# A change to a kernel

A Trainium2 kernel in raw Bass. Each change is traced through the code before it is run; then its result is given, and at the end why.

## The inputs

From the reference program:

~~~python
D_MODEL = 1024
BATCH = 1
SEQ = 2048
DEPTH = 1
DEC_BATCH = 8
DEC_SEQ = 16
PAST_LEN = 256
CHUNK = 64
LEFT_CHUNKS = 8
LEFT_CONTEXT = LEFT_CHUNKS * CHUNK
MIX_WIDTH = D_MODEL
HEAD_DIM = 64
ATT_WIDTH = MIX_WIDTH // 2
RWKV_WIDTH = MIX_WIDTH - ATT_WIDTH
ATT_HEADS = ATT_WIDTH // HEAD_DIM
RWKV_HEADS = RWKV_WIDTH // HEAD_DIM
MAX_REL_DIST = 128
DECAY_LORA = 64
ICLR_LORA = 64
RMS_EPS = 1e-6
GN_EPS = 64e-5
ATT_COLS = 4 * ATT_WIDTH
RWKV_SHIFT_COLS = 3 * RWKV_WIDTH + DECAY_LORA + ICLR_LORA
IN_COLS = ATT_COLS + RWKV_SHIFT_COLS + RWKV_WIDTH
kernel_name = 'hymba_chunkattn_rwkv7_stream_step'
F32 = jnp.float32
_drawn_inputs = setup_inputs
def setup_inputs(seed: int = 0) -> dict:
    key = jax.random.key(seed)
    ks = jax.random.split(key, 24)
    n = lambda i, shape: jax.random.normal(ks[i], shape, F32)
    win = min(LEFT_CONTEXT, PAST_LEN)
    return {
        'x_prompt': n(0, (BATCH, SEQ, D_MODEL)),
        'x_sample': n(1, (DEC_BATCH, DEC_SEQ, D_MODEL)),
        'cache_attn_k': n(2, (DEPTH, DEC_BATCH, ATT_HEADS, win, HEAD_DIM)),
        'cache_attn_v': n(3, (DEPTH, DEC_BATCH, ATT_HEADS, win, HEAD_DIM)),
        'state_rwkv_wkv': 0.1 * n(4, (DEPTH, DEC_BATCH, RWKV_HEADS, HEAD_DIM, HEAD_DIM)),
        'state_rwkv_shift': n(5, (DEPTH, DEC_BATCH, 1, RWKV_SHIFT_COLS)),
        'norm_gain': 1.0 + 0.05 * n(6, (DEPTH, D_MODEL)),
        'w_in': n(7, (DEPTH, D_MODEL, IN_COLS)) * D_MODEL ** -0.5,
        'q_norm_gain': 1.0 + 0.05 * n(8, (DEPTH, HEAD_DIM)),
        'k_norm_gain': 1.0 + 0.05 * n(9, (DEPTH, HEAD_DIM)),
        'rel_pos_bias': 0.1 * n(10, (DEPTH, ATT_HEADS, 2 * MAX_REL_DIST + 1)),
        'shift_mix': jax.random.uniform(ks[11], (DEPTH, RWKV_SHIFT_COLS), F32),
        'decay_base': jax.random.uniform(ks[12], (DEPTH, RWKV_WIDTH), F32, -6.0, -1.0),
        'decay_lora_up': 0.1 * n(13, (DEPTH, DECAY_LORA, RWKV_WIDTH)),
        'iclr_base': 0.1 * n(14, (DEPTH, RWKV_WIDTH)),
        'iclr_lora_up': n(15, (DEPTH, ICLR_LORA, RWKV_WIDTH)) * ICLR_LORA ** -0.5,
        'key_remove_scale': 0.85 + 0.05 * n(16, (DEPTH, RWKV_WIDTH)),
        'key_iclr_scale': 1.0 + 0.05 * n(17, (DEPTH, RWKV_WIDTH)),
        'bonus_scale': 0.1 * n(18, (DEPTH, RWKV_HEADS, HEAD_DIM)),
        'out_norm_gain': 1.0 + 0.05 * n(19, (DEPTH, RWKV_WIDTH)),
        'out_norm_bias': 0.01 * n(20, (DEPTH, RWKV_WIDTH)),
        'w_out': n(21, (DEPTH, MIX_WIDTH, D_MODEL)) * MIX_WIDTH ** -0.5,
    }
def setup_inputs(seed=0):
    import zlib
    import numpy as np
    out = dict(_drawn_inputs(seed))
    spreads = {}
    factors = {'q_norm_gain': 8.0, 'rel_pos_bias': 8.0, 'out_norm_gain': 3.085, 'out_norm_bias': 23.124}
    for name, (base, spread) in spreads.items():
        noise = np.random.default_rng([zlib.crc32(name.encode()), seed]).standard_normal(out[name].shape)
        drawn = base * np.exp(spread * noise) if base else spread * noise
        out[name] = __import__('jax').numpy.asarray(drawn.astype(out[name].dtype))
    for name, factor in factors.items():
        out[name] = (out[name] * factor).astype(out[name].dtype)
    return out
~~~

## The kernel

This version passes the check below. Parts that the changes do not touch are left out, as marked.

~~~python
import math
from contextlib import ExitStack
import concourse.bass as bass
from concourse import mybir
F32 = mybir.dt.float32
F32R = mybir.dt.float32r
ACT = mybir.ActivationFunctionType
ALU = mybir.AluOpType
AX_X = mybir.AxisListType.X
P = 128
D = 1024
KT = D // P
# ... lines 13 to 16 left out
TILES = 16
DEC = TILES
# ... lines 19 to 55 left out
SIZES = (4, 4, 3, 3, 3)
# ... lines 57 to 61 left out
        blocks, values = [(g, c, None) for c in range(XS_TILES)], [(g, None, a) for a in range(n)]
        at = 5 if g == 0 else 0
        units += blocks[:at]
        for i in range(n):
            units += [blocks[at + i], values[i]]
        units += blocks[at + n:]
    return units
SHIFT_UNITS = shift_units()
def shift_stores(j, before):
    return sum(q % 2 == j for q, (g, c, a) in enumerate(SHIFT_UNITS[:before]) if c is not None)
class Shared:
    def __init__(self, nc, ctx):
        self.nc = nc
        self.base = (nc.sbuf_base + 31) // 32 * 32
        ctx.enter_context(nc.sbuf_tensor("slab", [P, SHARED_W], F32))
        def sem(name):
            return ctx.enter_context(nc.semaphore("n_" + name))
# ... lines 79 to 84 stand in the diff
        self.out_w_loaded, self.out_w_hi, self.out_w_lo = [sem(f"out_w_loaded{i}") for i in range(4)], sem("out_w_hi"), sem("out_w_lo")
        self.g_loaded, self.o_loaded = [[sem(f"{n}{i}") for i in range(2)] for n in ("g_loaded", "o_loaded")]
        self.z_first_hi, self.z_first_lo = sem("z_first_hi"), sem("z_first_lo")
        self.silu_ready, self.z_ready = sem("silu_ready"), sem("z_ready")
        self.k_stored, self.v_stored, self.new_stored, self.att_stored = (sem(n + "_stored") for n in ("k", "v", "new", "att"))
        self.v_stored_by_token = sem("v_stored_by_token")
        self.xs_stored, self.shift_stored = [sem(f"xs_stored{i}") for i in range(2)], sem("shift_stored")
        self.o_stored, self.wkv_stored, self.y_stored = sem("o_stored"), sem("wkv_stored"), [sem(f"y_stored{i}") for i in range(2)]
        self.raw = [self.place(f"raw{i}", [P, KT, P], AT_RAW + i * D) for i in range(2)]
        self.shift_x = self.place("shift_x", [P, 4, KT, P], AT_XT)
        self.shift_w_first = [self.place("shift_w_" + n, [P, SHIFT_W0, KT, P], AT_W + i * SHIFT_W0 * D, F32R) for i, n in enumerate(("hi", "lo"))]
        self.shift_x_first = [self.place("shift_x_" + n, [P, KT, GT, P], AT_X + (2 * i + 1) * GT * D, F32R) for i, n in enumerate(("hi", "lo"))]
        self.xs = [self.place(f"xs{i}", [P, XS_TILES, P], w) for i, w in enumerate((AT_XS0, AT_XS1))]
        self.consts, self.params = self.place("consts", [P, CONST_W], AT_CONSTS), self.place("params", [P, PARAMS_W], AT_PARAMS)
        self.gate_w = [self.place("gate_w_" + n, [P, 2, KT, AW], AT_X + i * KT * D, F32R) for i, n in enumerate(("hi", "lo"))]
        self.gate_x = [self.place("gate_x_" + n, [P, KT, P], AT_GATE_X + i * D, F32R) for i, n in enumerate(("hi", "lo"))]
        self.out_w = [self.place("out_w_" + n, [P, KT, D], AT_X + i * KT * D, F32R) for i, n in enumerate(("hi", "lo"))]
# ... lines 102 to 108 left out
def attention_phase(nc, io, shared):
    with ExitStack() as ctx:
# ... lines 111 to 113 left out
        def sem(name):
            held.append(ctx.enter_context(nc.semaphore("a_" + name)))
            return held[-1]
        def bank(name, n=1):
            return ctx.enter_context(nc.psum_tensor("a_ps_" + name, [P, n * 512], F32))
        QKV = 3 * AW
# ... lines 120 to 143 left out
        w_raw = [words[:, i * QKV:(i + 1) * QKV] for words, n in ((stage, 3), (kT_words, 2), (v_words, 2)) for i in range(n)]
        RAWS = len(w_raw)
# ... lines 146 to 156 left out
        consts_loaded, bias_loaded, bias_less, bias_ready = sem("consts_loaded"), sem("bias_loaded"), sem("bias_less"), sem("bias_ready")
# ... lines 158 to 163 left out
        x_hi_ready, x_lo_ready = sem("x_hi_ready"), sem("x_lo_ready")
# ... lines 165 to 173 left out
        k_stored, v_stored, new_stored = shared.k_stored, shared.v_stored, shared.new_stored
# ... lines 175 to 184 left out
        def _(sp):
# ... lines 186 to 198 left out
            def load_w(k):
                wait(sp, w_lo_ready, k - RAWS + 1)
                sp.dma_start(w_raw[k % RAWS], io["w_in"][0, k * P:(k + 1) * P, 0:QKV]).then_inc(w_loaded[k % RAWS], 16)
# ... lines 202 to 204 left out
            def store_kv(t):
# ... lines 206 to 210 left out
                sp.dma_start(io["v_prompt_new"][0, 0, :, rows, :].rearrange("h s d -> s h d"),
                             v[:, t % RING, :].rearrange("p (h d) -> p h d", h=H)).then_inc(v_stored, 16)
# ... lines 213 to 215 left out
            def load_for_projection():
                sp.wait_ge(xT_stored, 16 * (TILES + 1))
                sp.dma_start(shared.raw[0][:].rearrange("p k n -> p (k n)"), io["w_shift"][0]).then_inc(shared.shift_w_loaded[0], 16)
                sp.wait_ge(x_sumsq, DEC + 1)
                sp.wait_ge(proj_ready, 3 * TILES)
# ... lines 221 to 224 left out
            sp.dma_start(consts[:], io["att_consts"]).then_inc(consts_loaded, 16)
# ... lines 226 to 246 left out
            for t in range(TILES):
# ... lines 248 to 269 left out
            store_o(TILES - 2)
            store_o(TILES - 1)
        @block.gpsimd
        def _(pool):
# ... lines 274 to 278 left out
            def split_lo(n):
                pool.wait_ge(x_hi_ready, n + 1)
                wait(pool, proj_ready, 3 * (n - 1))
                nc.gpsimd.tensor_tensor(x_lo[n % 2][:], xT[n % 3][:], x_hi[n % 2][:].bitcast(F32), ALU.subtract).then_inc(x_lo_ready, 1)
            def norm_x(n):
                pool.wait_ge(row_loaded, 16 * (n + 1))
                pool.wait_ge(x_lo_ready, n + 1)
# ... lines 286 to 297 left out
            pool.wait_ge(x_lo_ready, 1)
            split_lo(1)
            pool.wait_ge(consts_loaded, 16)
# ... lines 301 to 311 left out
            for t in range(TILES):
# ... lines 313 to 321 left out
        def _(act):
# ... lines 323 to 337 left out
            def split_w(k):
                act.wait_ge(w_loaded[k % RAWS], 16 * (k // RAWS + 1))
                nc.scalar.activation(w_hi[:, k, :], w_raw[k % RAWS], ACT.Copy, scale=gainT[:, k:k + 1]).then_inc(w_hi_ready, 1)
# ... lines 341 to 403 left out
            act.wait_ge(consts_loaded, 16)
# ... lines 405 to 418 left out
            for t in range(TILES):
# ... lines 420 to 455 left out
            read_pT(TILES - 1, NP - 1)
            for k in range(2, 4):
                split_shift_x(k)
            read_oT(TILES - 1)
        @block.vector
        def _(dve):
            def split_lo():
                dve.wait_ge(x_hi_ready, 1)
                nc.vector.tensor_tensor(x_lo[0][:], xT[0][:], x_hi[0][:].bitcast(F32), ALU.subtract).then_inc(x_lo_ready, 1)
            def split_w(k):
                dve.wait_ge(w_hi_ready, k + 1)
                nc.vector.scalar_tensor_tensor(out=w_lo[:, k, :], in0=w_raw[k % RAWS], scalar=gainT[:, k:k + 1], in1=w_hi[:, k, :].bitcast(F32),
# ... lines 468 to 513 left out
            dve.wait_ge(consts_loaded, 16)
# ... lines 515 to 520 left out
            for t in range(TILES):
# ... lines 522 to 534 left out
            normalise(TILES - 2)
            invert(TILES - 1)
            for k in range(4):
                split_shift_x(k)
            normalise(TILES - 1)
        @block.tensor
        def _(pe):
            def first_projection():
                pe.wait_ge(x_hi_ready, 1)
                pe.wait_ge(x_lo_ready, 1)
# ... lines 545 to 552 left out
            def projection(n):
                for g in range(3):
                    for k in range(KT):
                        for i, (a, w) in enumerate(((x_hi, w_hi), (x_hi, w_lo), (x_lo, w_hi))):
                            if k == 0 and i == 0:
                                if g == 0:
                                    pe.wait_ge(x_hi_ready, n + 1)
                                    pe.wait_ge(x_lo_ready, n + 1)
# ... lines 561 to 596 left out
            def turn_probs(t, c):
# ... lines 598 to 604 left out
                pe.wait_ge(new_biased, min(s + 2, NP * TILES))
# ... lines 606 to 621 left out
            def turn_o(t):
                pe.wait_ge(oT_ready, t + 1)
                pe.wait_ge(qkT_ready, min(2 * (t + 2), 2 * DEC) + 2)
                wait(pe, out_ready, t if t == TILES - 1 else 0)
# ... lines 626 to 637 left out
            for t in range(TILES):
# ... lines 639 to 663 left out
            weigh_values(TILES - 1, 2)
            turn_o(TILES - 2)
            turn_probs(TILES - 1, 3)
            weigh_values(TILES - 1, 3)
            turn_o(TILES - 1)
# ... lines 669 to 697 left out
def rwkv_projection_phase(nc, io, shared):
    with ExitStack() as ctx:
# ... lines 700 to 702 left out
        def sem(name):
            held.append(ctx.enter_context(nc.semaphore("j_" + name)))
            return held[-1]
# ... lines 706 to 722 left out
        w_raw, xT = shared.raw, shared.shift_x
        x_hi, x_lo = ([shared.shift_x_first[m], at(f"x_{n}1", [P, KT, GT, P], AT_X + 2 * m * GT * D, F32R)] for m, n in enumerate(("hi", "lo")))
        (gate_hi, gate_lo), (gate_x_hi, gate_x_lo) = shared.gate_w, shared.gate_x
        xs_first, r_consts, r_params = shared.xs, shared.consts, shared.params
# ... lines 727 to 733 left out
        x_hi_ready, x_lo_ready = shared.shift_x_hi, shared.shift_x_lo
# ... lines 735 to 737 left out
        v_copied, v_less, v_shared, v_mixed, v_stored = sem("v_copied"), sem("v_less"), sem("v_shared"), sem("v_mixed"), shared.v_stored_by_token
        GROUPS = len(SIZES) - 1
# ... lines 740 to 745 left out
        def prompt_cols(g):
            return (SIZES[g] - (g == GROUPS)) * P
# ... lines 748 to 768 left out
        def kept(eng):
            eng.wait_ge(shared.k_stored, 16 * 4)
            eng.wait_ge(shared.v_stored, 16 * 4)
            eng.wait_ge(shared.new_stored, 16 * 4)
        @block.sync
        def _(sp):
            def load_w(b):
                sp.dma_start(w_raw[b % 2][:].rearrange("p k n -> p (k n)"), io["w_shift"][W_ORDER[b]]).then_inc(w_loaded[b % 2], 16)
# ... lines 777 to 780 left out
            def load_gate_w(i):
                wait(sp, shared.gate_w_lo, i)
                sp.dma_start(w_raw[0][:].rearrange("p k n -> p (k n)"), io["w_gate"][i]).then_inc(shared.gate_w_loaded[i % 2], 16)
# ... lines 784 to 796 left out
            def store_v(t):
                sp.wait_ge(v_mixed, t + 1)
                for n in range(2):
                    tokens = slice(n * CH, (n + 1) * CH)
                    rows = v_raw[t % 2][tokens].rearrange("l (c g d) -> l c g d", g=2, d=HD)
                    for g in range(2):
                        sp.dma_start(io["v_tok"][t, g * CH:(g + 1) * CH, n * PAIRS * HD:(n + 1) * PAIRS * HD].rearrange("l (c d) -> l c d", d=HD),
                                     rows[:, :, g, :]).then_inc(v_stored, 16)
            sp.dma_start(shift_in[:], io["shift_in"]).then_inc(mix_loaded, 16)
            sp.wait_ge(v_zero, 1)
            sp.dma_start(io["v_raw"][0:1, :], v_prev[0:1, :]).then_inc(v_set_up, 16)
            sp.dma_start(io["v_raw_sample"][:, 0, :], io["shift_v"][1:1 + NS, :]).then_inc(v_set_up, 16)
            for b in range(2, SHIFT_TILES):
                sp.wait_ge(w_lo_ready, b - 1)
                if b == 6:
                    sp.wait_ge(shared.att_stored, 16 * TILES)
                load_w(b)
                if b == 3:
                    sp.wait_ge(x_lo_ready, KT)
                    load_x(1)
            sp.dma_start(v_share[:], io["shift_v"][0:1, :].broadcast_to([P, AW])).then_inc(mix_loaded, 16)
            for g in range(GROUPS + 1):
                for q, m, c, a, j, i in units(g):
                    if g == GROUPS and c == 0:
                        load_gate_w(1)
# ... lines 822 to 839 stand in the diff
                    sp.wait_ge(x_lo_ready, KT * (g + 2))
                    if g + 2 <= GROUPS:
                        load_x(g + 2)
                    if g == 1:
                        load_gate_w(0)
                        sp.dma_start(w_raw[1][:], io["xT"][0]).then_inc(shared.gate_x_loaded[0], 16)
                    if g == GROUPS - 1:
                        for j in range(2):
                            sp.wait_ge(stored[j], 16 * shift_stores(j, first_unit[1]))
                        load_xs(0)
            for j in range(2):
                sp.wait_ge(parted[j], mixes(len(SHIFT_UNITS) + j))
            sp.dma_start(io["shift_new"], last_cols[:]).then_inc(last_stored, 16)
            sp.wait_ge(v_raw_stored, 16 * (DEC + 1))
            sp.dma_start(io["shift_v_new"][0:1, :], io["v_raw"][TILES * P:TILES * P + 1, :]).then_inc(last_stored, 16)
            sp.dma_start(io["shift_v_new"][1:1 + NS, :], io["v_raw_sample"][:, SL, :]).then_inc(last_stored, 16)
        @block.gpsimd
# ... lines 857 to 875 left out
        def _(act):
            def split_w(b):
                act.wait_ge(w_loaded[b % 2], 16 * (b // 2 + 1))
                nc.scalar.activation(w_hi[W_ORDER[b]], w_raw[b % 2][:], ACT.Copy).then_inc(w_hi_ready, 1)
# ... lines 880 to 893 left out
            def split_gate_w(i):
                if i == 0:
                    for j in range(2):
                        act.wait_ge(projected[j], done(GROUPS - 1, j))
                act.wait_ge(shared.gate_w_loaded[i % 2], 16 * (i // 2 + 1))
                nc.scalar.activation(gate_hi[:, 0, 2 * i:2 * i + 2, :], w_raw[0][:].rearrange("p k n -> p (k n)").rearrange("p (k n) -> p k n", k=2),
                                     ACT.Copy).then_inc(shared.gate_w_hi, 1)
            def split_gate_x():
                act.wait_ge(shared.gate_x_loaded[0], 16)
                nc.scalar.activation(gate_x_hi[:], w_raw[1][:], ACT.Copy).then_inc(shared.gate_x_hi, 2)
# ... lines 904 to 910 left out
            for g in range(GROUPS + 1):
                for q, m, c, a, j, i in units(g):
# ... lines 913 to 916 left out
                    if a is not None:
                        t = tile_of(g, a)
                        if g == 0:
                            act.wait_ge(x_lo_ready, KT + 4 * (t % 2) + 4)
                        wait(act, v_stored, 64 * (t - 1))
                        nc.scalar.activation(v_raw[t % 2], ps[j][:], ACT.Copy).then_inc(v_copied, 1)
                    else:
# ... lines 924 to 933 left out
                        if g == GROUPS:
# ... lines 935 to 941 left out
                    if g < GROUPS:
                        for k in splits(g, m):
                            split_x(g + 1, k)
                    if g == GROUPS and m in GATE_AT:
                        split_gate_w(GATE_AT.index(m))
                    if g == GROUPS and m == 2:
# ... lines 948 to 950 left out
        def _(dve):
            def split_w(b):
                dve.wait_ge(w_hi_ready, b + 1)
                nc.vector.tensor_tensor(w_lo[W_ORDER[b]], w_raw[b % 2][:], w_hi[W_ORDER[b]].bitcast(F32), ALU.subtract).then_inc(w_lo_ready, 1)
            def split_x(g, k):
                n, hi = tiles_of(g), x_hi[g % 2]
                dve.wait_ge(x_hi_ready, KT * g + k + 1)
                nc.vector.tensor_tensor(x_lo[g % 2][:, k, 0:n, :], xT[:, 0:n, k, :], hi[:, k, 0:n, :].bitcast(F32),
                                        ALU.subtract).then_inc(x_lo_ready, 1)
            def split_gate_w(i):
                dve.wait_ge(shared.gate_w_hi, i + 1)
                nc.vector.tensor_tensor(gate_lo[:, 0, 2 * i:2 * i + 2, :], w_raw[0][:].rearrange("p k n -> p (k n)").rearrange("p (k n) -> p k n", k=2),
                                        gate_hi[:, 0, 2 * i:2 * i + 2, :].bitcast(F32), ALU.subtract).then_inc(shared.gate_w_lo, 1)
            def split_gate_x():
                dve.wait_ge(shared.gate_x_hi, 2)
                nc.vector.tensor_tensor(gate_x_lo[:], w_raw[1][:], gate_x_hi[:].bitcast(F32), ALU.subtract).then_inc(shared.gate_x_lo, 2)
# ... lines 967 to 971 left out
            for g in range(GROUPS + 1):
                for q, m, c, a, j, i in units(g):
# ... lines 974 to 976 left out
                    if c is not None:
# ... lines 978 to 982 left out
                        if g == GROUPS:
# ... lines 984 to 986 left out
                    if g < GROUPS:
                        for k in splits(g, m):
                            split_x(g + 1, k)
                    if g == GROUPS and m in GATE_AT:
                        split_gate_w(GATE_AT.index(m))
                    if g == GROUPS and m == 2:
                        split_gate_x()
        @block.tensor
        def _(pe):
            for g in range(GROUPS + 1):
                n = tiles_of(g)
                for q, m, c, a, j, i in units(g):
# ... lines 999 to 1005 left out
                    for k in range(KT):
                        if m == 0:
                            pe.wait_ge(x_lo_ready, KT * g + k + 1)
# ... lines 1009 to 1021 left out
    while any(a is not None for a in at):
        i = min((a, i) for i, a in enumerate(at) if a is not None)[1]
        at[i] = next(runs[i], None)
def rwkv_phase(nc, io, shared):
    with ExitStack() as ctx:
# ... lines 1027 to 1029 left out
        def sem(name):
            held.append(ctx.enter_context(nc.semaphore("r_" + name)))
            return held[-1]
# ... lines 1033 to 1124 left out
        params_loaded, xs_loaded, states_loaded = shared.params_loaded, shared.xs_loaded, sem("states_loaded")
        r_loaded, v_loaded = sems2("r_loaded"), sems2("v_loaded")
        gate_w_loaded, gate_x_loaded, gate_written, gate_copied = shared.gate_w_loaded, shared.gate_x_loaded, sem("gate_written"), sem("gate_copied")
        gate_stored, w_hi_ready, w_lo_ready, x_hi_ready, x_lo_ready = sems2("gate_stored"), shared.gate_w_hi, shared.gate_w_lo, shared.gate_x_hi, shared.gate_x_lo
# ... lines 1129 to 1167 left out
            return None
        def free_bank(t, name):
            earlier = job_before(t, name)
            if earlier:
                nc.tensor.wait_ge(job_read[earlier[0]], earlier[1] + 1)
            return ps_job[place(name)[0]], job_written[name]
        def written(eng, t, name):
            eng.wait_ge(job_written[name], t + 1)
            return ps_job[place(name)[0]], job_read[name]
        def was_written(eng, t, name):
            wait(eng, job_written[name], t)
        def was_read(eng, t, name):
            eng.wait_ge(job_read[name], t + 1)
        def need(eng, t, *names):
            for n in names:
                eng.wait_ge(ready[n], t + 1)
# ... lines 1184 to 1192 stand in the diff
        def out_bank(j):
            return ps_job[0] if j else ps_gate
        gate_blocks = [(j, slice(k, k + 2)) for j in range(2) for k in range(0, KT, 2)]
        def gate_block(ap):
            return ap.rearrange("p k n -> p (k n)").rearrange("p (k n) -> p k n", k=2)
        XS_STORES = [shift_stores(j, len(SHIFT_UNITS)) for j in range(2)]
        def nothing(t, u, mode):
            return iter(())
        def mode_of(t):
            return "s" if t == DEC else "p"
        AHEAD = 1
        LAST_TAIL = 34
        def later(run, by):
            for key in run:
                yield key + by
        def tiles(eng, front, back, mix=nothing, tail=nothing, gates=nothing, first_gates=nothing, out=nothing):
# ... lines 1209 to 1231 left out
        def arrived(eng, t, u):
            eng.wait_ge(xs_loaded[u], 8 * t + 16 - 8 * u)
        def v_arrived(eng, t, u):
            eng.wait_ge(v_loaded[u], 48 * (t // 2 + 1))
        def r_arrived(eng, t, u):
            wait(eng, r_loaded[u], 8 * t - 8 * u)
        ctx.callback(clear_semaphores, nc, held)
        block = ctx.enter_context(nc.Block())
        @block.sync
        def _(sp):
            def load_xs(t, u, part, loaded):
                sp.dma_start(xs[u][:, part, :], io["xs_T"][part, :, t * P:(t + 1) * P].rearrange("c p n -> p c n")).then_inc(loaded[u], 16)
            def load_gate_w(i):
                sp.dma_start(x_raw[i % 2][:].rearrange("p k n -> p (k n)"), io["w_gate"][i]).then_inc(gate_w_loaded[i % 2], 16)
            def load_gate_x(t):
                sp.dma_start(x_raw[t % 2][:], io["xT"][t]).then_inc(gate_x_loaded[t % 2], 16)
# ... lines 1248 to 1255 stand in the diff
            load_gate_w(last_w)
            sp.wait_ge(w_lo_ready, last_w + 1)
            load_gate_x(1)
            sp.dma_start(states[:], io["state_in"]).then_inc(states_loaded, 16)
            def store_gates(t, j):
                sp.wait_ge(gate_copied, 2 * t + 1 + j)
                sp.dma_start(io["gates"][t * P:(t + 1) * P, j * AW:(j + 1) * AW], gate_out[j][:]).then_inc(gate_stored[j], 16)
# ... lines 1263 to 1269 stand in the diff
            def load_go(n, gate_loaded, att_loaded):
                rows, b = slice(n * P, (n + 1) * P), n % 2
                sp.dma_start(z_gate[b][:].rearrange("p g n -> p (g n)"), io["gates"][rows, :]).then_inc(gate_loaded, 16)
                sp.dma_start(z_att[b][:, 0, :], io["o_att"][rows, :]).then_inc(att_loaded, 16)
                sp.dma_start(z_att[b][:, 1, :], io["o_rwkv"][rows, :]).then_inc(att_loaded, 16)
            def load_x_half(n, j):
                sp.dma_start(gate_out[j][:], rows_of(io["x_prompt"], D)[n * P:(n + 1) * P, OUT_X[j]]).then_inc(x_half_loaded[j], 16)
            def store_y(n, j):
                sp.wait_ge(y_added, 2 * n + j + 1)
                sp.dma_start(rows_of(io["y_prompt"], D)[n * P:(n + 1) * P, OUT_X[j]], gate_out[j][:]).then_inc(y_stored[j], 16)
            def first_out():
                for name in ("B1", "K1", "bonus", "kk_sum"):
                    was_written(sp, DEC + 1, name)
                for j in range(2):
                    sp.wait_ge(gate_stored[j], 16 * 4)
                sp.wait_ge(o_stored, 64 * 4)
                load_go(0, go_loaded[0], go_loaded[0])
            def gates(t, u, mode):
                if t == DEC:
                    yield 0.5
                    sp.wait_ge(x_lo_ready, 2 * (DEC + 1))
                    load_out_w(0)
                    load_out_w(1)
                for j in range(2):
# ... lines 1294 to 1298 left out
                    if j == 0 and t < DEC:
                        sp.wait_ge(x_lo_ready, 2 * t)
# ... lines 1301 to 1332 left out
            def front(t, u, mode):
# ... lines 1334 to 1336 left out
                sp.wait_ge(shared.v_stored_by_token, 64 * (TILES + 1))
# ... lines 1338 to 1347 left out
            def back(t, u, mode):
                if mode == "s":
                    yield 20
                    sp.wait_ge(state_ready, NCH * TILES)
                    sp.dma_start(io["wkv_prompt_new"], state[:]).then_inc(stored, 16)
                    for n in range(NCH):
                        yield 45 + n
                        sp.wait_ge(dec_state, n + 1)
                        now = slice(n * NB, (n + 1) * NB)
                        sp.dma_start(io["wkv_sample_new"][:, :, now, :].rearrange("p c b d -> p c (b d)"),
                                     states[:, :, now, :].rearrange("p c b d -> p c (b d)")).then_inc(stored, 16)
            tiles(sp, front, back, mix, tail, gates, first_gates, out)
            for j in range(2):
                sp.wait_ge(gate_stored[j], 16 * (TILES + 1))
            sp.wait_ge(o_stored, 64 * TILES)
        @block.gpsimd
        def _(pool):
            nc.gpsimd.memset(g_run[:], 1.0).then_inc(set_up, 1)
# ... lines 1366 to 1374 stand in the diff
                past(pool, t, "kk_hi", "kk_sq", "kk_n")
                nc.gpsimd.tensor_tensor(c4(kk[:]), xs[u][:, 4:8], spread(param("key_remove_scale"), P), ALU.mult).then_inc(ready["kk"], 1)
                yield 21.6
                need(pool, t, "kk", "acc")
                past(pool, t, "kk_lo")
                nc.gpsimd.tensor_tensor(kk_sq[:], kk[:], kk[:], ALU.mult).then_inc(ready["kk_sq"], 1)
            def front(t, u, mode):
                yield 0
                need(pool, t, "fac")
                past(pool, t, "kt", "rkr")
                nc.gpsimd.tensor_tensor(c4(kmod[:]), xs[u][:, 4:8], c4(fac[:]), ALU.mult).then_inc(ready["kmod"], 1)
                yield 2
                was_written(pool, t, "bonus")
                r_arrived(pool, t, u)
                nc.gpsimd.tensor_tensor(c4(rk[:]), xs[u][:, 0:4], spread(param("bonus_scale"), P), ALU.mult).then_inc(ready["rk"], 1)
                yield 3
                need(pool, t, "rk", "kmod")
                nc.gpsimd.tensor_tensor(rk[:], rk[:], kmod[:], ALU.mult).then_inc(ready["rkr"], 1)
                yield 7
                need(pool, t, "kk_n")
# ... lines 1395 to 1400 stand in the diff
            def back(t, u, mode):
                if mode == "s":
                    streams = const("stream_of").rearrange("p (o b q) -> p o b q", o=1, q=1).broadcast_to([P, PAIRS, NB, HD])
                    def of_streams(x, n):
                        return x[:, units_of(n), :].rearrange("p m (o d) -> p m o d", o=1).broadcast_to([P, PAIRS, NB, HD])
                    for n in range(NCH):
                        yield (17, 28.2)[n]
                        pool.wait_ge(z_ready, LP * (t - 1) + LP)
                        wait(pool, dec_written, n)
                        v_arrived(pool, t, u)
                        nc.gpsimd.tensor_tensor(v_of, of_streams(v_swap[u], n), streams, ALU.mult).then_inc(v_masked, 1)
                        if n == 1:
                            yield 30
                            was_read(pool, t, "bonus")
                            nc.gpsimd.tensor_tensor(w_mat, v_tok[u][:], spread(bonus[u][:], HD), ALU.mult).then_inc(ready["v_bonus"], 1)
                            need(pool, t, "v_bonus")
# ... lines 1417 to 1446 left out
            def split_x(t):
                for i in range(2):
                    ks = slice(4 * i, 4 * i + 4)
                    pool.wait_ge(x_hi_ready, 2 * t + i + 1)
                    nc.gpsimd.tensor_tensor(x_lo[:, ks, :], x_raw[t % 2][:, ks, :], x_hi[:, ks, :].bitcast(F32), ALU.subtract).then_inc(x_lo_ready, 1)
# ... lines 1452 to 1463 left out
        def _(act):
# ... lines 1465 to 1551 left out
                act.wait_ge(gate_written, 2 * t + 1 + j)
                wait(act, gate_stored[j], 16 * t)
                nc.scalar.activation(gate_out[j][:], ps_gate[:], ACT.Copy).then_inc(gate_copied, 1)
            def gates(t, u, mode):
                for j in range(2):
                    yield (12.4, 32.5)[j]
                    copy_gates(t, j)
                if t < DEC:
                    yield 32.6
                    split_x(t + 1)
            def first_gates(t, u, mode):
                for i in range(4 + 2 * t, 6 + 2 * t):
                    yield GATE_W_AT[t][i % 2]
                    j, ks = gate_blocks[i]
                    act.wait_ge(gate_w_loaded[i % 2], 16 * (i // 2 + 1))
                    nc.scalar.activation(w_hi[:, j, ks, :], gate_block(x_raw[i % 2][:]), ACT.Copy).then_inc(w_hi_ready, 1)
                    if i == 6:
# ... lines 1569 to 1575 stand in the diff
                act.wait_ge(loaded, 48 if loaded is go_loaded[n % 2] else 16)
                nc.scalar.activation(z_gate[n % 2][:], z_gate[n % 2][:], ACT.Silu).then_inc(opened, 1)
            def out(t, u, mode):
                def split_w(k):
                    if k == 0:
                        act.wait_ge(gate_written, 2 * (DEC + 1))
                    act.wait_ge(shared.out_w_loaded[k % 4], 16 * (k // 4 + 1))
                    nc.scalar.activation(out_hi[:, k, :], out_raw[k % 4][:].rearrange("p k n -> p (k n)"), ACT.Copy).then_inc(shared.out_w_hi, 1)
                def round_z(n, i):
                    act.wait_ge(z_turned, 2 * n + i + 1)
                    nc.scalar.activation(z_hi[n][:, 4 * i:4 * i + 4, :].rearrange("p k n -> p (k n)"), ps_job[i][:], ACT.Copy).then_inc(z_hi_ready, 1)
                yield 0.2
                split_w(0)
                open_gates(0, go_loaded[0], z_opened)
                split_w(1)
                yield 3.3
                for i in range(2):
# ... lines 1593 to 1601 left out
                for i in range(2):
                    round_z(1, i)
                yield 22
                for n in range(2):
                    open_gates(2 + n, shared.g_loaded[n], shared.silu_ready)
                act.preload_act_table_set(ACT_TABLES)
                for i in range(2):
                    yield 31.6 + 2 * i
                    act.wait_ge(y_summed, 2)
                    act.wait_ge(z_turned, 5 + i)
                    nc.scalar.activation(x_hi[:, 4 * i:4 * i + 4, :].rearrange("p k n -> p (k n)"), ps_job[1][:], ACT.Copy).then_inc(shared.z_first_hi, 1)
                for j in range(2):
                    yield 50 + j
                    act.wait_ge(y_added, 2 + j + 1)
                    act.dma_start(rows_of(io["y_prompt"], D)[P:2 * P, OUT_X[j]], gate_out[j][:]).then_inc(y_stored[j], 16)
            tiles(act, front, back, mix, tail, gates, first_gates, out)
# ... lines 1618 to 1623 stand in the diff
                was_read(dve, t, "decay")
                past(dve, t, "g_run", "inv_g")
                nc.vector.tensor_tensor_scan(acc[:], const("run", mode), sig[:], 0.0, ALU.mult, ALU.add).then_inc(ready["acc"], 1)
                yield 21
                was_read(dve, t, "iclr")
                past(dve, t, "kmod")
                for c in range(PAIRS):
                    last = nc.vector.tensor_scalar(fac[:, pair_cols(c)], a_gate[:, pair_cols(c)], param("key_iclr_scale")[:, c:c + 1],
                                                   kiclr_rest[:, c:c + 1], ALU.mult, ALU.add)
                last.then_inc(ready["fac"], 1)
                yield 23
                need(dve, t, "kk_hi", "kk_sq")
                was_written(dve, t, "kk_sum")
                nc.vector.tensor_tensor(kk_lo[:], kk_sq[:], kk_hi[:].bitcast(F32), ALU.subtract).then_inc(ready["kk_lo"], 1)
                yield 32.45
                ps, read = written(dve, t, "kk_sum")
# ... lines 1640 to 1744 left out
            def tail(t, u, mode):
# ... lines 1746 to 1760 left out
                    nc.vector.tensor_tensor(halves[0], halves[1], gain, ALU.mult).then_inc(ready["y_gained"], 1)
                yield 7.7
                need(dve, t, "y_sq")
                nc.vector.tensor_reduce(y_var, heads(y_sq[:]), AX_X, ALU.add).then_inc(ready["y_var"], 1)
                if mode == "s":
                    yield 8.8
                    need(dve, t, "y_rstd", "y_gained", "y_sq")
                    nc.vector.tensor_tensor(heads(y_tok[:]), rhs[:], spread(y_rstd, HD), ALU.mult).then_inc(ready["y_scaled"], 1)
                    need(dve, t, "y_scaled")
                    dve.wait_ge(ready["y_based"], TILES + 1)
                    nc.vector.tensor_tensor(y_tok[:], y_tok[:], w_temp[:], ALU.add).then_inc(ready["out"], 1)
            def first_gates(t, u, mode):
                for i in range(4 + 2 * t, 6 + 2 * t):
                    yield GATE_W_AT[t][i % 2] + 1
                    j, ks = gate_blocks[i]
                    dve.wait_ge(w_hi_ready, i + 1)
# ... lines 1777 to 1783 stand in the diff
                dve.wait_ge(y_summed, 2 * n + j + 1)
                dve.wait_ge(x_half_loaded[j], 16 * (n + 1))
                nc.vector.tensor_tensor(gate_out[j][:], gate_out[j][:], out_bank(j)[:], ALU.add).then_inc(y_added, 1)
            def out(t, u, mode):
                def split_w(k):
                    dve.wait_ge(shared.out_w_hi, k + 1)
                    nc.vector.tensor_tensor(out_lo[:, k, :], out_raw[k % 4][:].rearrange("p k n -> p (k n)"), out_hi[:, k, :].bitcast(F32),
                                            ALU.subtract).then_inc(shared.out_w_lo, 1)
                def gate(n, out, opened, done):
                    dve.wait_ge(opened, n % 2 + 1)
                    nc.vector.tensor_tensor(out[:], z_att[n % 2][:], z_gate[n % 2][:], ALU.mult).then_inc(done, 1)
                def split_z(n, i):
                    dve.wait_ge(z_hi_ready, 2 * n + i + 1)
                    nc.vector.tensor_tensor(z_lo[n][:, 4 * i:4 * i + 4, :].rearrange("p k n -> p (k n)"), ps_job[i][:],
                                            z_hi[n][:, 4 * i:4 * i + 4, :].rearrange("p k n -> p (k n)").bitcast(F32), ALU.subtract).then_inc(z_lo_ready, 1)
                yield 1.3
# ... lines 1800 to 1829 left out
            tiles(dve, front, back, mix, tail, first_gates=first_gates, out=out)
            add_x(1, 1)
        @block.tensor
        def _(pe):
            all_units = [(n, c) for n in range(NCH) for c in range(PAIRS)]
            def turn_two(t, name, src, name_swap, src_swap):
                ps, done = free_bank(t, name)
                ps_swap, done_swap = free_bank(t, name_swap)
                for n, c in all_units:
                    for g in range(2):
                        last = nc.tensor.matmul(ps[half(g), cols(n, c)], src[half(g), c, chunk(n)], ident[half(g), half(g)],
                                                start=True, stop=True)
                    for g in range(2):
                        last_swap = nc.tensor.matmul(ps_swap[half(1 - g), cols(n, c)], src_swap[half(g), c, chunk(n)], ident[half(g), half(g)],
                                                     start=True, stop=True)
                last.then_inc(done, 1)
                last_swap.then_inc(done_swap, 1)
# ... lines 1847 to 1853 stand in the diff
                ps_i, done_i = free_bank(t, "iclr")
                for c in range(PAIRS):
                    last_d = nc.tensor.matmul(ps_d[:, pair_cols(c)], lora_w[0:HD, pair_cols(c)], th[:], start=True, stop=True)
                    last_i = nc.tensor.matmul(ps_i[:, pair_cols(c)], lora_w[HD:P, pair_cols(c)], xs[u][HD:P, CT - 1, :], start=True, stop=True)
                last_d.then_inc(done_d, 1)
                last_i.then_inc(done_i, 1)
                yield 30.05
                pe.wait_ge(head_sums_ready, 1)
                need(pe, t, "kk_hi", "kk_lo")
                ps, done = free_bank(t, "kk_sum")
                nc.tensor.matmul(ps[:], head_sums[:], kk_hi[:], start=True, stop=False)
# ... lines 1865 to 1870 stand in the diff
                    for g in range(2):
                        last = nc.tensor.matmul(ps[half(g), 2 * unit(n, c):2 * unit(n, c) + 2], c4(rk[:])[half(g), c, chunk(n)],
                                                const("head_ones")[half(g), g * HD:g * HD + 2], start=True, stop=True)
                last.then_inc(done, 1)
                yield 21.8
                need(pe, t, "kt", "bt")
                turn_two(t, "b_tok", c4(bt[:]), "k_tok", c4(kt[:]))
                need(pe, t, "ahat", "rhat")
                for n in range(NCH):
                    yield GRAM_AT[n]
                    ps_b, done_b = free_bank(t, f"B{n}")
                    ps_k, done_k = free_bank(t, f"K{n}")
                    for c in range(PAIRS):
                        for g in range(2):
                            last_b = nc.tensor.matmul(ps_b[half(g), pair_cols(c)], c4(bt[:])[half(g), c, chunk(n)],
                                                      ar[u][half(g), c, n].rearrange("p k l -> p (k l)"), start=True, stop=True)
# ... lines 1887 to 1891 left out
            def back(t, u, mode):
# ... lines 1893 to 1948 left out
                def solve(n):
                    for c in range(PAIRS):
                        if n == 0:
                            value(0, 1, c, ps_rhs)
                        elif mode == "p":
# ... lines 1954 to 2020 left out
            def gate_products(t, j, b):
                for i in range(4 * b, 4 * b + 4):
                    k, m = divmod(i, 3)
                    if i == 0:
                        pe.wait_ge(x_lo_ready, 2 * t + 1)
                        wait(pe, gate_copied, 2 * t + j)
                    if i == 12:
                        pe.wait_ge(x_lo_ready, 2 * t + 2)
# ... lines 2029 to 2039 left out
            def first_gates(t, u, mode):
                for b, key in FIRST_GATES[t]:
# ... lines 2042 to 2093 left out
def output_phase(nc, io, shared):
    with ExitStack() as ctx:
        def sb(name, shape, dt=F32):
            return ctx.enter_context(nc.sbuf_tensor("o_" + name, shape, dt))
        def sem(name):
            return ctx.enter_context(nc.semaphore("o_" + name))
# ... lines 2100 to 2144 left out
        def _(sp):
            def load_go(n):
# ... lines 2147 to 2149 left out
                if n == LAST:
                    sp.wait_ge(shared.o_stored, 64 * (TILES + 1))
# ... lines 2152 to 2203 left out
            sp.wait_ge(shared.v_stored, 16 * 4)
# ... lines 2205 to 2373 left out
_OUTS = [("y_prompt", (1, TILES * P, D)), ("y_sample", (NS, SL, D)),
# ... lines 2375 to 2378 left out
_SCRATCH = [("xT", (TILES + 1, P, KT, P)), ("rstd", (TILES + 1, P)), ("o_att", ((TILES + 1) * P, AW)), ("o_rwkv", ((TILES + 1) * P, AW)),
            ("gates", ((TILES + 1) * P, D)), ("xs_T", (XS_TILES, P, (TILES + 1) * P)),
            ("v_raw", (1 + TILES * P, AW)), ("v_raw_sample", (NS, 1 + SL, AW)), ("v_tok", (TILES + 1, P, AW)), ("qT_new", (P, PAIRS, P)), ("kT_new", (P, PAIRS, P)), ("v_new", (P, AW)), ("k_new", (P, AW))]
def program(nc, io):
    with ExitStack() as ctx:
        shared = Shared(nc, ctx)
# ... lines 2385 to 2388 left out
def laid_out(inputs):
# ... lines 2390 to 2398 left out
    out = {"params": [by_channel(n) for n in ("decay_base", "iclr_base", "key_remove_scale", "key_iclr_scale")],
           "w_shift": blocks(w[:, 4 * AW:4 * AW + SHIFT_COLS], P),
           "w_gate": np.concatenate([g.reshape(KT // 2, 2, P, AW).transpose(0, 2, 1, 3).reshape(KT // 2, P, 2 * AW) for g in gate_cols]),
# ... lines 2402 to 2415 left out
    out["x_T"] = x.reshape(TILES + 1, P, KT, P).transpose(0, 3, 2, 1)
# ... lines 2417 to 2424 left out
    out["shape_consts"] = np.concatenate(list(shape_constants().values()), 1)
# ... lines 2426 to 2442 left out
    arrays, io = {}, {}
# ... lines 2444 to 2446 left out
        io[name] = nc.dram_tensor(f"in_{name}", a.shape, F32, kind="ExternalInput").ap()
    for name, a in laid_out({n: _np.asarray(a) for n, a in inputs.items()}).items():
        arrays[f"in_{name}"] = a
        io[name] = nc.dram_tensor(f"in_{name}", a.shape, F32, kind="ExternalInput").ap()
    for name, shape in _OUTS:
        io[name] = nc.dram_tensor(f"out_{name}", shape, F32, kind="ExternalOutput").ap()
    for name, shape in _SCRATCH:
        io[name] = nc.dram_tensor(f"scratch_{name}", shape, F32, kind="Internal").ap()
# ... lines 2455 to 2457 left out
~~~

## The check

Each version is built for the chip and then run in the instruction-level simulator with its race detector on. The run must end, and the outputs must be finite and agree with the reference within bounds. A version can fail by a data race, a semaphore race, a deadlock, NaN or inf, wrong values, a read of memory that it has not written, or a refusal by the build. The simulator fills memory that was never written with NaN and refuses most reads of bytes that still belong to an earlier tile.

## Change 1, to the kernel above

~~~diff
--- before.py
+++ after.py
@@ -79,6 +79,7 @@
         self.shift_w_hi, self.shift_w_lo, self.shift_x_hi, self.shift_x_lo = (sem("shift_" + n) for n in ("w_hi", "w_lo", "x_hi", "x_lo"))
         self.shift_w_loaded, self.shift_x_loaded = [sem(f"shift_w_loaded{i}") for i in range(2)], sem("shift_x_loaded")
         self.xs_loaded, self.params_loaded = [sem(f"xs_loaded{i}") for i in range(2)], sem("params_loaded")
+        self.consts_loaded = sem("consts_loaded")
         self.gate_w_loaded, self.gate_x_loaded = [[sem(f"{n}{i}") for i in range(2)] for n in ("gate_w_loaded", "gate_x_loaded")]
         self.gate_w_hi, self.gate_w_lo = sem("gate_w_hi"), sem("gate_w_lo")
         self.gate_x_hi, self.gate_x_lo = sem("gate_x_hi"), sem("gate_x_lo")
@@ -822,18 +823,25 @@
                     if g == GROUPS and c == 1:
                         sp.wait_ge(projected[j], i + 1)
                         load_xs(1)
+                        store_v(TILES - 2)
                     if a is not None:
                         t = tile_of(g, a)
                         turn_rows(t)
-                        store_v(t)
-                        if t == DEC:
-                            sp.wait_ge(v_stored, 64 * (DEC + 1))
-                            sp.dma_start(r_consts[:], io["shape_consts"]).then_inc(shared.params_loaded, 16)
+                        if g < GROUPS:
+                            store_v(t)
+                        elif a == 1:
+                            load_gate_w(2)
+                            store_v(t)
                     if g == GROUPS and c == 4:
                         sp.wait_ge(projected[j], i + 1)
                         sp.dma_start(r_params[:], io["params"]).then_inc(shared.params_loaded, 16)
-                    if g == GROUPS and c in (2, 3, 5):
-                        load_gate_w({2: 2, 3: 3, 5: 4}[c])
+                        load_gate_w(3)
+                        store_v(DEC)
+                        sp.wait_ge(shared.gate_x_lo, 2)
+                        sp.dma_start(w_raw[1][:].rearrange("p k n -> p (k n)"), io["w_gate"][5]).then_inc(shared.gate_w_loaded[1], 16)
+                        load_gate_w(4)
+                        sp.wait_ge(v_stored, 64 * (DEC + 1))
+                        sp.dma_start(r_consts[:], io["shape_consts"]).then_inc(shared.consts_loaded, 16)
                 if g == 0:
                     sp.wait_ge(w_lo_ready, SHIFT_TILES)
                 if g < GROUPS:
@@ -1184,9 +1192,9 @@
         def past(eng, t, *names):
             for n in names:
                 wait(eng, ready[n], t)
-        FIRST_GATES = ([(0, 10), (1, 17), (2, 18), (3, 19), (4, 33)],
-                       [(5, 10), (6, 10.5), (7, 12), (8, 13), (9, 19), (10, 20), (11, 21)])
-        GATE_W_AT = ((22.5, 24), (10.2, 14.5))
+        FIRST_GATES = ([(0, 10), (1, 17), (2, 18), (3, 19), (4, 29)],
+                       [(5, 10), (6, 10.5), (7, 12), (8, 13), (9, 24.5), (10, 27), (11, 28.5)])
+        GATE_W_AT = ((13, 14), (10.2, 14.5))
         OUT_AT = (6.4, 8.4, 10.4, 12, 13, 14, 15, 16, 17, 18, 19, 20, 22, 24, 25, 25.5, 28.5, 30, 33, 34, 36, 37, 38, 39)
         NEXT_TURN_AT = (17, 19)
         OUT_X = tuple(slice(j * 512, (j + 1) * 512) for j in range(2))
@@ -1248,8 +1256,6 @@
             last_w = len(gate_blocks) - 1
             for j in range(2):
                 sp.wait_ge(shared.xs_stored[j], 16 * XS_STORES[j])
-            sp.wait_ge(x_lo_ready, 2)
-            load_gate_w(last_w - 2)
             sp.wait_ge(w_lo_ready, last_w - 2)
             load_gate_w(last_w - 1)
             sp.wait_ge(w_lo_ready, last_w - 1)
@@ -1263,7 +1269,7 @@
             def first_gates(t, u, mode):
                 if t == 1:
                     for j in range(2):
-                        yield (12, 24)[j]
+                        yield (12, 30)[j]
                         store_gates(0, j)
             def load_out_w(k):
                 sp.dma_start(out_raw[k % 4][:].rearrange("p k n -> p (k n)"), io["w_out"][0, k * P:(k + 1) * P, :]).then_inc(shared.out_w_loaded[k % 4], 16)
@@ -1366,9 +1372,10 @@
             nc.gpsimd.memset(state[:], 0.0).then_inc(set_up, 1)
             nc.gpsimd.memset(gn_eps, GN_EPS).then_inc(set_up, 1)
             nc.gpsimd.memset(ln_back, 8 * 0.6931471805599453).then_inc(set_up, 1)
-            pool.wait_ge(params_loaded, 32)
+            pool.wait_ge(params_loaded, 16)
             nc.gpsimd.tensor_scalar(kiclr_rest[:], param("key_iclr_scale"), -1.0, 1.0, ALU.mult, ALU.add).then_inc(set_up, 1)
             pool.wait_ge(set_up, 5)
+            consts_loaded = shared.consts_loaded
             def mix(t, u, mode):
                 yield 16.4
                 arrived(pool, t, u)
@@ -1395,6 +1402,7 @@
                 past(pool, t, "bt")
                 nc.gpsimd.tensor_tensor(bmul[:], kk_n[:], a_gate[:], ALU.mult).then_inc(ready["bmul"], 1)
                 yield 30.3
+                pool.wait_ge(consts_loaded, 16)
                 was_read(pool, t, "B0")
                 was_read(pool, t, "B1")
                 nc.gpsimd.tensor_tensor(bm[u][:, :, 0, :], bm[u][:, :, 0, :], repeated(const("eye"), UNITS), ALU.add).then_inc(ready["a_eye"], 1)
@@ -1569,7 +1577,7 @@
                         yield 11
                         copy_gates(0, 0)
                 if t == 1:
-                    yield 23
+                    yield 28.9
                     copy_gates(0, 1)
                     split_x(1)
             def open_gates(n, loaded, opened):
@@ -1618,6 +1626,7 @@
         @block.vector
         def _(dve):
             dve.wait_ge(set_up, 5)
+            dve.wait_ge(shared.consts_loaded, 16)
             nc.vector.tensor_copy(head_sums[:], const("head_ones")).then_inc(head_sums_ready, 1)
             def mix(t, u, mode):
                 yield 20.4
@@ -1777,7 +1786,7 @@
                     nc.vector.tensor_tensor(w_lo[:, j, ks, :], gate_block(x_raw[i % 2][:]), w_hi[:, j, ks, :].bitcast(F32),
                                             ALU.subtract).then_inc(w_lo_ready, 1)
                 if t == 1:
-                    yield 24.6
+                    yield 29.9
                     dve.wait_ge(x_hi_ready, 4)
                     nc.vector.tensor_tensor(x_lo[:], x_raw[1][:], x_hi[:].bitcast(F32), ALU.subtract).then_inc(x_lo_ready, 2)
             def add_x(n, j):
@@ -1847,7 +1856,7 @@
             def mix(t, u, mode):
                 yield 15.5
                 if t == 0:
-                    pe.wait_ge(params_loaded, 32)
+                    pe.wait_ge(params_loaded, 16)
                     pe.wait_ge(set_up, 5)
                 need(pe, t, "tanh")
                 ps_d, done_d = free_bank(t, "decay")
@@ -1865,6 +1874,7 @@
                 nc.tensor.matmul(ps[:], head_sums[:], kk_lo[:], start=False, stop=True).then_inc(done, 1)
             def front(t, u, mode):
                 yield 11.5
+                pe.wait_ge(shared.consts_loaded, 16)
                 need(pe, t, "rkr")
                 ps, done = free_bank(t, "bonus")
                 for n, c in all_units:
~~~

### Trace

1. Hunks in order.
 - Shared: new semaphore `consts_loaded`.
 - Projection SP, last group: `store_v(14)` moves to c == 1. At a == 1 come `load_gate_w(2)` and `store_v(15)`. At c == 4 come `r_params`, `load_gate_w(3)`, `store_v(DEC)`, a wait on `gate_x_lo`, `w_gate[5]` into `w_raw[1]` on `gate_w_loaded[1]`, `load_gate_w(4)`, then `r_consts`.
 - Tables: new keys in `FIRST_GATES` and `GATE_W_AT`.
 - rwkv SP: the load of block 5 and its `x_lo_ready` wait go. The second gate store moves to key 30.
 - Pool: `params_loaded` threshold becomes 16, with a `consts_loaded` wait at 30.3.
 - ACT: second copy and split at 28.9.
 - DVE: `consts_loaded` wait at the start, split at 29.9.
 - PE: `params_loaded` 16 in `mix`, `consts_loaded` wait in `front`.

2. Order of the last group. `SIZES[4]` is 3, so the tiles are 14, 15 and DEC. With `at` 0 the units run c0, a0, c1, a1, c2, a2, c3, c4, and so on. Thus m is 2 for c1, 3 for a1, 5 for a2 and 7 for c4.

3. Is any `store_v` lost or reordered? Groups below 4 still store at once. In group 4 the order is 14 at c1, 15 at a1, 16 at c4. That is each tile once, in the old order. The copy of tile 16 waits `wait(act, v_stored, 64 * (t - 1))`, which is 960: tiles 0 to 14. All of these are issued by c1, so the copy at m = 5 does not need store 15 or 16. No cycle forms there.

4. Can `load_gate_w(2)` before `store_v(15)` block? It waits for `gate_w_lo` 2, which is split 1. Load 1 was issued at c0. `GATE_AT` is left out, but the old SP order put load 2 only one unit later, and ACT needs store 15 for no copy in the phase. No cycle shows in printed lines.

5. Semaphore values for the gate weights. `gate_w_loaded[0]` takes blocks 0, 2, 4, 6 to 16, 32, 48, 64. `gate_w_loaded[1]` takes blocks 1, 3, 5, 7 to the same values. Block 5 in rwkv waits `16 * (i // 2 + 1)`, which is 48, and the new DMA supplies that increment. The destination `w_raw[1]` is `shared.raw[1]`; the binding of `x_raw` is left out.

6. Is `w_raw[1]` free when block 5 lands? It held xT tile 0. ACT reads it for `gate_x_hi`, and DVE then reads it and adds 2 to `gate_x_lo`. The line `sp.wait_ge(shared.gate_x_lo, 2)` closes the overwrite.

7. Block 4 goes to `w_raw[0]` after `wait(sp, shared.gate_w_lo, 4)`, so split 3 has read it. Block 4 also finds block 2 fully consumed, so `gate_w_loaded[0]` is chained.

8. Is `gate_w_loaded[1]` chained in the same way? The issue order at c4 is: `load_gate_w(3)`, adding 16 to it; `store_v(DEC)`; the wait for `gate_x_lo`; then block 5, adding 16 to the same semaphore. The wait for split 3, `gate_w_lo` 4, comes only inside `load_gate_w(4)`, after block 5 has been issued. The question is whether a wait in between implies that load 3 has landed.

9. First wait: `sp.wait_ge(v_mixed, t + 1)`, value 17. The code that increments `v_mixed` is left out. The old order settles it: SP waited for that value in `store_v(DEC)` at a2, m = 5, and issued `load_gate_w(3)` only at c3, m = 6. Had mixing tile DEC needed split 3, the old version would have deadlocked. The consumer code is unchanged, so this wait does not imply load 3.

10. Second wait: `gate_x_lo` 2. Its producers run at m == 2. Split 3 cannot come before them in ACT's order, because the old load 3 was issued after SP had waited for tile DEC, whose copy is ACT's m = 5. Load 3 is issued now at m = 7. This wait does not imply load 3 either.

11. So loads 3 and 5 can be in flight together. ACT's split 3 does `act.wait_ge(shared.gate_w_loaded[i % 2], 16 * (i // 2 + 1))`, value 32, from a base of 16. It needs 16 increments out of 32 outstanding. The Trainium skill's page "DMA: Bandwidth & Descriptors" says that the engines of a DMA finish independently, and that two DMAs in flight on one semaphore can fill each other's count. Being on one SP queue does not mean that load 3's 16 increments all land first. The value 32 can come partly from block 5 while block 3 is still landing in `w_raw[0]`.

12. Did the passing version have this? Block 5 was then issued in rwkv after `sp.wait_ge(x_lo_ready, 2)` and `load_gate_w(4)`, whose wait for `gate_w_lo` 4 proves split 3 done. The removed order carried the chain, and the new block issues 5 ahead of it.

13. `consts_loaded` has one DMA and waits of 16, so no mixing. `params_loaded` now has one DMA and the printed waits became 16. A remaining wait for 32 on another engine would lie in left-out lines. DVE waits before `tensor_copy(head_sums[:], const("head_ones"))`; PE waits before `const("head_ones")` in `front`; Pool waits before `const("eye")`. ACT's const reads, if any, are left out. The `r_consts` write still follows `sp.wait_ge(v_stored, 64 * (DEC + 1))`.

14. The rwkv loads: block 6 waits for `w_lo_ready` 5, freeing slot 0; block 7 waits for 6, freeing slot 1; tile 1 of x waits for 8. These close. PE's block (6, 10.5) waits for `gate_copied` 1, supplied at key 11 by ACT without needing PE work later than block 5. The second copy at 28.9 follows block 11 at 28.5, and the split of x at 29.9 follows its ACT half. The SP store at 30 follows the copy. The keys in each generator rise.

15. Weighing. The only fault found in printed lines is the shared count on `gate_w_loaded[1]`: the wait for 32 has two unordered DMAs that can meet it. If the wait passed early, the stale read of `w_raw[0]` would be its consequence, so the semaphore race comes first. The doubt is whether the checker treats two DMAs of one issuing queue as ordered in completion. The forecast is a semaphore race on ACT's wait in `split_gate_w(3)`.

Verdict before the run: it fails with a semaphore race (chance of passing: 35 in 100).

### Result

The version failed with a semaphore race.

~~~text
SemaphoreRace: SP (I-6464) increments semaphore 112:n_gate_w_loaded1 from 32 to 48 and is not ordered after Activation (I-7112)'s wait for it >= 32, which can be met by SP (I-6457) (incremented it to 32) and also by this update: on hardware the wait may pass after either.
~~~

## Trying a fix

Step 11 found it: Activation's I-7112 is split 3's wait for 32 on `n_gate_w_loaded1`, SP's I-6457 is load 3, and I-6464 is block 5's increment to 48. `load_gate_w(4)` must precede block 5, because its wait for `gate_w_lo` 4 proves that split 3 has passed.

~~~diff
--- before.py
+++ after.py
@@ -838,7 +838,7 @@
                         load_gate_w(3)
                         store_v(DEC)
+                        load_gate_w(4)
                         sp.wait_ge(shared.gate_x_lo, 2)
                         sp.dma_start(w_raw[1][:].rearrange("p k n -> p (k n)"), io["w_gate"][5]).then_inc(shared.gate_w_loaded[1], 16)
-                        load_gate_w(4)
                         sp.wait_ge(v_stored, 64 * (DEC + 1))
                         sp.dma_start(r_consts[:], io["shape_consts"]).then_inc(shared.consts_loaded, 16)
~~~

Block 5 now follows SP's wait for `gate_w_lo` 4. DVE supplies that value after `gate_w_hi` 4, which ACT raises after its wait for 32. Counts are unchanged, and both loads use different buffers and semaphores. Split 3 needs load 3, already issued, so no new cycle shows. The remaining risk is a second fault behind this one, such as a constant read early or a key order in left-out lines. Chance of passing: 80 in 100.

The patched version passed the check.

The run confirms that load 4 ahead of block 5 removes the race; the patched version was not run on a chip. The patch cures the fault, and block 5's load can no longer overlap split 3. "`load_gate_w(4)` must precede block 5" is too strong: a bare `sp.wait_ge(shared.gate_w_lo, 4)` before block 5 would give the same order. The new keys were not tested alone.

## Why change 1 failed

The rule behind the message is that, for DMA loads like these, an increment that a wait did not count has to be ordered after that wait or after the increments it counted. Before the change SP's order gave this, since block 5 was issued only after load 4's wait for split 3. A chip could otherwise split stale weights, with part of block 3 not yet landed in `w_raw[0]`; that is not run.

The trace in hindsight. The forecast was right, by the right cause. Steps 8 to 11 decided it. Step 9 leaned on left-out `v_mixed` producers and argued from the old issue order; the result agrees. Step 14's "block 6 waits for `w_lo_ready` 5" and "block 7 waits for 6" match `last_w - 2` and `last_w - 1` with `last_w` 7. The result settles step 15's doubt: the checker did not take these two DMAs of the one SP queue as ordered in completion. The wait for 32 that step 13 thought might remain did not show: the patched version ran to its end.

To carry over. When a DMA load is issued earlier than before, look at each wait that counts only earlier increments of its semaphore. Check that the load's increment is ordered after that wait or after the increments that the wait counts. Here the wait that proved it sat inside a helper call that the load had been moved ahead of.
